# A change to a kernel

A Trainium2 kernel in Tile for eight cores. Each change is traced through the code before it is run; then its result is given, and at the end why.

## The inputs

From the reference program:

~~~python
D_MODEL = 2048
BATCH = 1
SEQ = 256
DEPTH = 2
CHUNK = 64
LEFT_CHUNKS = 8
BAND = (LEFT_CHUNKS + 1) * CHUNK
HEAD_DIM = 128
N_HEADS_TOTAL = D_MODEL // HEAD_DIM
N_HEADS_MEM = 4
N_HEADS_MAIN = N_HEADS_TOTAL - N_HEADS_MEM
W_MAIN = N_HEADS_MAIN * HEAD_DIM
W_MEM = N_HEADS_MEM * HEAD_DIM
N_MEM = 256
D_FF = 4 * D_MODEL
REL_CLIP = 256
Q_BLOCK = 128
N_A = DEPTH // 2
N_B = DEPTH - N_A
EPS = 1e-6
kernel_name = "yoco_chunked_relpos_stickbreaking_memory_block"
_drawn_inputs = setup_float32
def setup_float32(seed: int = 0) -> dict:
    key = jax.random.key(0)
    ks = jax.random.split(key, 16)
    f32 = jnp.float32
    nrm = lambda k, shape, s: jax.random.normal(k, shape, f32) * s
    gain = lambda k, shape: 1.0 + 0.05 * jax.random.normal(k, shape, f32)
    return {
        "x": nrm(ks[0], (BATCH, SEQ, D_MODEL), 1.0),
        "mem": nrm(ks[1], (BATCH, N_MEM, D_MODEL), 1.0),
        "norm_attn": gain(ks[2], (DEPTH, D_MODEL)),
        "norm_mem": gain(ks[3], (DEPTH, D_MODEL)),
        "norm_mlp": gain(ks[4], (DEPTH, D_MODEL)),
        "w_in_a": nrm(ks[5], (N_A, D_MODEL, 3 * W_MAIN + W_MEM), D_MODEL ** -0.5),
        "qk_gain_a": gain(ks[6], (N_A, 2, HEAD_DIM)),
        "rel_bias": nrm(ks[7], (N_A, 2 * REL_CLIP + 1, N_HEADS_MAIN), 0.1),
        "norm_kv": gain(ks[8], (D_MODEL,)),
        "w_kv_shared": nrm(ks[9], (D_MODEL, 2 * W_MAIN), D_MODEL ** -0.5),
        "w_q_b": nrm(ks[10], (N_B, D_MODEL, W_MAIN + W_MEM), D_MODEL ** -0.5),
        "w_mem_kv": nrm(ks[11], (DEPTH, D_MODEL, 2 * W_MEM), D_MODEL ** -0.5),
        "qk_gain_mem": gain(ks[12], (DEPTH, 2, HEAD_DIM)),
        "w_o": nrm(ks[13], (DEPTH, D_MODEL, D_MODEL), D_MODEL ** -0.5),
        "w_mlp_in": nrm(ks[14], (DEPTH, D_MODEL, D_FF), D_MODEL ** -0.5),
        "w_mlp_out": nrm(ks[15], (DEPTH, D_FF, D_MODEL), D_FF ** -0.5),
    }
def setup_float32(seed=0):
    import zlib
    import numpy as np
    out = dict(_drawn_inputs(seed))
    spreads = {}
    factors = {'norm_attn': 3.75,
     'norm_mem': 8.0,
     'qk_gain_a': 5.636,
     'rel_bias': 4.152,
     'norm_kv': 2.882,
     'qk_gain_mem': 8.0}
    for name, (base, spread) in spreads.items():
        noise = np.random.default_rng([zlib.crc32(name.encode()), seed]).standard_normal(out[name].shape)
        drawn = base * np.exp(spread * noise) if base else spread * noise
        out[name] = __import__('jax').numpy.asarray(drawn.astype(out[name].dtype))
    for name, factor in factors.items():
        out[name] = (out[name] * factor).astype(out[name].dtype)
    return out
def setup_inputs():
    return {k: jnp.asarray(v).astype(jnp.bfloat16) for k, v in setup_float32(0).items()}
~~~

## The kernel

This version passes the check below. Parts that the changes do not touch are left out, as marked.

~~~python
import math
import numpy as np
from concourse import mybir
import concourse.bass as bass
ALL = ("core_a", "core_b", "hbm")
RG = [list(range(8))]
NEG = -1.0e30
def input_shard_spec():
    return {
        "norm_mlp": (None, ALL),
        "norm_kv": (ALL,),
        "w_q_b": (None, None, ALL),
        "w_o": (None, None, ALL),
        "w_mlp_in": (None, None, ALL),
        "w_mlp_out": (None, ALL, None),
    }
def kernel(tc, ins, outs):
    nc = tc.nc
    bf = mybir.dt.bfloat16
    f16 = mybir.dt.float16
    f32 = mybir.dt.float32
    A = mybir.ActivationFunctionType
    O = mybir.AluOpType
# ... lines 24 to 36 stand in the diff
        tc.sbuf_pool(name="cst", bufs=1) as cp,
        tc.sbuf_pool(name="mw", bufs=1) as mwp,
        tc.sbuf_pool(name="a4", bufs=11) as a4p,
        tc.sbuf_pool(name="sm", bufs=2) as sp,
        tc.psum_pool(name="pj", bufs=4) as pj,
# ... lines 42 to 47 stand in the diff
        memr = pid >= 6
        c6 = (pid % 6) * 256
# ... lines 50 to 56 stand in the diff
            i = nc.sync.dma_start(out=dst, in_=src) if cond is None else nc.sync.dma_start(out=dst, in_=src, cond=cond)
            if order:
# ... lines 59 to 67 stand in the diff
                if t is tile:
                    after(inst, i, mybir.DependencyClass.Sync)
        def by_role(eng, tile, dst, src_main, src_mem, conds):
            i = eng.dma_start(out=dst, in_=src_main, cond=conds[0])
            j = eng.dma_start(out=dst, in_=src_mem, cond=conds[1])
            tc.declare_no_dep(j.ins, i.ins, reason="only one of the two writes")
            pairs.append((tile, i))
            if eng is nc.sync:
                if order:
                    after(i, order[-1], mybir.DependencyClass.NoSync)
                    after(j, order[-1], mybir.DependencyClass.NoSync)
                order.append(j)
        sp_role = (main, memr)
        act_role = (pida < 6, pida >= 6)
        na, nm_ = ins["norm_attn"], ins["norm_mem"]
        def cols(v):
            return v.rearrange("(k p) -> k p", p=128)
        gsa = cp.tile([32, 128], bf, name="gsa")
# ... lines 86 to 100 stand in the diff
        paced = []
        def slow(dst, src):
            i = load(dst, src)
            paced.append(i)
            if len(paced) > 2:
                after(i, paced[-3], mybir.DependencyClass.Sync)
# ... lines 107 to 114 stand in the diff
        qa, qm = ins["qk_gain_a"], ins["qk_gain_mem"]
        V.memset(gq[1][:], 1.0)
        V.memset(gk[1][:], 1.0)
        for j, g in enumerate((gk, gq)):
            by_role(nc.sync, g[0], g[0][:], qa[0, 1 - j:2 - j, :].partition_broadcast(128), qm[0, 1 - j:2 - j, :].partition_broadcast(128), sp_role)
        S.dma_start(out=rol[:], in_=roles[bass.ds(pida, 1), :, :].rearrange("a p c -> (a p) c"))
        with nc.allow_non_contiguous_dma(reason="bias columns"):
            S.dma_start(out=scr[:, 0:513], in_=ins["rel_bias"][0].rearrange("r h -> h r")[bass.ds((pida % 6) * 2, 2), :])
        H = cp.tile([128, 2, 256], bf, name="H")
        load(H[:], bass.AP(scr, 129, [[1, 128], [520, 2], [1, 256]]))
        by_role(nc.sync, wv0, wv0[:], wia[:, :, bass.ds(c6 + 3072, 256)], wmk[0][:, :, bass.ds(c2 + 512, 256)], sp_role)
        load(gsb[0:16, :], cols(nm_[1]))
        load(gsb[16:20, :], ins["norm_mlp"].rearrange("l (a p) -> (l a) p", p=128))
        load(gsb[20:22, :], cols(ins["norm_kv"]))
# ... lines 129 to 172 stand in the diff
        idb = cp.tile([128, 128], bf, name="idb")
        V.tensor_copy(idb[:], idf[:])
        idh = cp.tile([128, 128], f16, name="idh")
        V.tensor_copy(idh[:], idf[:])
        ones = cp.tile([128, 128], f32, name="ones")
        V.memset(ones[:], 1.0)
        cst = cp.tile([128, 4], f32, name="cst")
        V.memset(cst[:, 0:1], 1e-6)
        V.memset(cst[:, 1:2], -0.5 * math.log(128.0))
        V.memset(cst[:, 2:3], -math.log(128.0))
        EPS, LNS, LN128 = cst[:, 0:1], cst[:, 1:2], cst[:, 2:3]
        gain = cp.tile([128, 56], f32, name="gain")
        def gain_columns(rows, c, n):
            pg = at.tile([128, 32], bf, name="pg", tag="at")
            need(PE.transpose(pg[:, 0:n], rows[:], idb[0:n, 0:n]), rows)
            V.tensor_copy(gain[:, c:c + n], pg[:, 0:n])
        def feat_major(src, g0, name, act=()):
            dst = a4(f16, [128, 16, 128], name)
            for j in range(2):
                ps = pj.tile([128, 8, 128], bf, name="pst", tag="pj")
                for i in range(8):
                    k = j * 8 + i
                    need(PE.transpose(ps[:, i, :], src[:, k * 128:(k + 1) * 128], idb[:]), src)
                if j in act:
                    for i in range(8):
                        k = j * 8 + i
                        S.activation(dst[:, k, :], ps[:, i, :], A.Copy, scale=gain[:, g0 + k:g0 + k + 1])
                else:
                    V.tensor_tensor(dst[:, j * 8:j * 8 + 8, :], ps[:], gain[:, g0 + j * 8:g0 + j * 8 + 8].unsqueeze(2).to_broadcast([128, 8, 128]), O.mult)
            return dst
        def norm_stats(src_ss, scale, name):
            L = sp.tile([128, 1], f32, name="stL")
            S.activation(L[:], src_ss, A.Ln, scale=scale, bias=EPS)
            r = cp.tile([128, 4], f32, name=name)
            S.activation(r[:, 0:1], L[:], A.Exp, scale=-0.5)
            S.activation(r[:, 1:2], L[:], A.Exp, scale=-1.0, bias=LN128)
            V.tensor_scalar(r[:, 2:3], L[:], -0.5, None, O.mult)
            V.tensor_scalar(r[:, 3:4], r[:, 2:3], LNS, None, O.add)
            return r
        junk = a4(bf, [128, 2048], "junk")
        def row_stats(src, name):
            ss = sp.tile([128, 1], f32, name="ss")
            need(S.activation(junk[:], src[:], A.Square, accum_out=ss[:]), src)
            return norm_stats(ss[:], 1.0 / 2048, name)
        def head_ss(ps):
            ss = sp.tile([128, 2], f32, name="hss")
            junk = sp.tile([128, 128], bf, name="junkh")
            for s in range(2):
                S.activation(junk[:], ps[:, s * 128:(s + 1) * 128], A.Square, accum_out=ss[:, s:s + 1])
            return ss
        def head_scale(ss, r2s, lnr):
            L = sp.tile([128, 2], f32, name="hL")
            S.activation(L[:], ss[:], A.Ln, scale=r2s, bias=EPS)
            e = sp.tile([128, 2], f32, name="hE")
            S.activation(e[:], L[:], A.Exp, scale=-0.5, bias=lnr)
            return e
        def scaled_heads(ps, sc, g, name):
            n = sp.tile([128, 256], f32, name=name)
            for s in range(2):
                need(V.scalar_tensor_tensor(n[:, s * 128:(s + 1) * 128], ps[:, s * 128:(s + 1) * 128], sc[:, s:s + 1], g[:], O.mult, O.mult), g)
            return n
        def heads_T(n):
            ps = at.tile([128, 2, 128], f32, name="psT", tag="at")
            for s in range(2):
                PE.transpose(ps[:, s, :], n[:, s * 128:(s + 1) * 128], idf[:])
            return ps
        first_mm, last_mm = [], []
        def project(act, *ws):
            ps = pj.tile([128, 512], f32, name="pspj", tag="pj")
            for i, w in enumerate(ws):
                for k in range(16):
                    m = PE.matmul(ps[:, i * 256:i * 256 + 256], lhsT=act[:, k, :], rhs=w[:, k, :], start=k == 0, stop=k == 15)
                    need(m, w)
            last_mm.append(m)
            return ps
        bias0 = []
        mask1 = cp.tile([128, 2, 256], bf, name="mask1")
        def make_bias():
# ... lines 251 to 257 left out
            for b in range(2):
                t = cp.tile([128, 2, 256], bf, name=f"bias0_{b}")
                n = 128 * (b + 1)
                for s in range(2):
                    V.scalar_tensor_tensor(t[:, s, 0:n], H[:, s, 0:n][:, ::-1], F1, m0f[:, b, 0:n], O.mult, O.add)
                    if b == 0:
                        V.tensor_copy(t[:, s, 128:256], m0f[:, 0, 128:256])
                bias0.append(t)
        def make_mask():
            m1 = a4(f32, [128, 2, 256], "m1")
            G.memset(m1[:], 0.0)
            for b in range(2):
                G.affine_select(out=m1[:, b, :], in_=m1[:, b, :], compare_op=O.is_gt, fill=NEG, base=128 * b, pattern=[[-1, 256]], channel_multiplier=1)
            V.tensor_scalar(mask1[:], m1[:], F1, None, O.mult)
        def gather(t, n, dt, name, b):
            g = a4(dt, [128, 8, n], name)
            with tc.collective(replica_groups=RG, shared_outs=[g[:]], sems=1, stream=b) as cc:
                (rs,) = cc.sems
                inc = cc.remote_dma_broadcast_einops(g[:], t[:], remote_sem=rs, repeat="R p f -> S p R f")
                cc.wait_inc(rs, inc, acquire=[g[:]])
            return g
# ... lines 279 to 285 stand in the diff
            return t[:, :, b * 128:(b + 1) * 128]
        def k0_post(b, ps):
            e = head_scale(head_ss(ps), s2r[b][:, 1:2], s2r[b][:, 2:3])
            return scaled_heads(ps, e, gk[0], "kn")
        def vproj0(b):
            ps = project(s2T[b], wv0)
# ... lines 292 to 304 stand in the diff
        def q_fin(qn):
            pT = heads_T(qn)
            qT = sp.tile([128, 2, 128], f32, name="qT")
            S.copy(qT[:], pT[:])
            return qT
        def softmax0(b, qT):
            sc = at.tile([128, 2, 256], f32, name="sc", tag="at")
            for s in range(2):
                PE.matmul(sc[:, s, :], lhsT=idb[:], rhs=bias0[b][:, s, :], start=True, stop=False)
                PE.matmul(sc[:, s, :], lhsT=qT[:, s, :], rhs=kT[:, s, :], start=False, stop=True)
            nm = sp.tile([128, 2], f32, name="nm")
            V.reduce_max(nm[:], sc[:], axis=X, negate=True)
            ex = sp.tile([128, 2, 256], f32, name="ex")
            l = sp.tile([128, 2], f32, name="l")
            for s in range(2):
                S.activation(ex[:, s, :], sc[:, s, :], A.Exp, bias=nm[:, s:s + 1], accum_out=l[:, s:s + 1])
            rl = sp.tile([128, 2], f32, name="rl")
            V.reciprocal(rl[:], l[:])
            P = sp.tile([128, 2, 256], f16, name="P")
            for s in range(2):
                V.tensor_scalar(P[:, s, :], ex[:, s, :], rl[:, s:s + 1], None, O.mult)
            return [P[:, 0, :], P[:, 1, :]]
        def probs_T(P):
            PT = []
            for s in range(2):
                ps = at.tile([128, 2, 128], f16, name="psP", tag="at")
                for kb in range(2):
                    PE.transpose(ps[:, kb, :], P[s][:, kb * 128:(kb + 1) * 128], idh[:])
                t = sp.tile([128, 2, 128], f16, name=f"PT{s}")
                S.copy(t[:], ps[:])
                PT.append(t)
            return PT
        def values(l, b, PT):
# ... lines 338 to 345 stand in the diff
        def out_proj(l, b, yg):
            ps = pj.tile([128, 2, 128], f32, name="pswo", tag="pj")
            for j in range(2):
                for k in range(16):
                    PE.matmul(ps[:, j, :], lhsT=wo[l][:, k, j * 128:(j + 1) * 128], rhs=yg[:, k // 2, (k % 2) * 128:(k % 2) * 128 + 128], start=k == 0, stop=k == 15)
            V.tensor_tensor(hT[b][:], hT[b][:], ps[:], O.add)
        def send_h(b, cols, name):
            hg = sp.tile([128, len(cols) * 256], f16, name=f"hg{len(cols)}")
            gs = [a4(f16, [128, 8, 256], f"{name}_{i}") for i in range(len(cols))]
            with tc.collective(replica_groups=RG, shared_outs=[g[:] for g in gs], sems=len(cols), stream=b) as cc:
                for i, c in enumerate(cols):
                    for j in range(2):
                        V.tensor_scalar(hg[:, i * 256 + j * 128:i * 256 + (j + 1) * 128], hT[b][:, j, :], gain[:, c + j:c + j + 1], None, O.mult)
                incs = [cc.remote_dma_broadcast_einops(gs[i][:], hg[:, i * 256:(i + 1) * 256], remote_sem=cc.sems[i], repeat="R p f -> S p R f") for i in range(len(cols))]
                for i, inc in enumerate(incs):
                    cc.wait_inc(cc.sems[i], inc, acquire=[gs[i][:]])
            sq = sp.tile([128, 2, 128], f32, name="sq")
            S.activation(sq[:], hT[b][:], A.Square)
            return gs, sq
        def send_ss(b, sq):
            ps = at.tile([128, 1], f32, name="pss", tag="at")
# ... lines 367 to 371 left out
            with tc.collective(replica_groups=RG, shared_outs=[sg[:]], sems=1, stream=2 + b) as cc:
                inc = cc.remote_dma_broadcast_einops(sg[:], st[:], remote_sem=cc.sems[0], repeat="R p f -> S p R f")
                cc.wait_inc(cc.sems[0], inc, acquire=[sg[:]])
            return sg
        def recv_ss(sg):
            ss = sp.tile([128, 1], f32, name="ssr")
            V.reduce_sum(ss[:], sg[:, :, 0], axis=X)
            return ss
        def inv_ms(ss):
            t = sp.tile([128, 1], f32, name="ims")
            V.tensor_scalar(t[:], ss[:], 1.0 / 2048, 1e-6, O.mult, O.add)
            r2 = sp.tile([128, 1], f32, name="r2")
            V.reciprocal(r2[:], t[:])
            return r2
        def mlp_in(l, hg, g, q):
            ps = pj.tile([128, 2, 128], f32, name="psin", tag="pj")
            w = win[l][q]
            for i in range(2):
                for k in range(16):
                    PE.matmul(ps[:, i, :], lhsT=w[:, k, i * 128:i * 128 + 128], rhs=hg[:, k // 2, (k % 2) * 128:(k % 2) * 128 + 128], start=k == 0, stop=k == 15)
            r = sp.tile([128, 2, 128], f32, name="relu")
            S.activation(r[:], ps[:], A.Relu)
            V.scalar_tensor_tensor(g[:, q * 2:q * 2 + 2, :], ps[:], 0.0, r[:], O.max, O.mult)
        def mlp_out(l, g, part, q):
# ... lines 396 to 404 stand in the diff
            o, p = part[:, 2 * q:2 * q + 2, :], ps[:].rearrange("p (a f) -> p a f", a=2)
            if q % 2 == 0:
                S.copy(o, p)
            else:
                V.tensor_copy(o, p)
        def new_g():
            return sp.tile([128, 8, 128], bf, name="g")
        def new_part():
            return a4(bf, [128, 8, 256], "part")
        def exchange(t, b):
            rc = a4(bf, [128, 8, 256], "rc")
            with tc.collective(replica_groups=RG, shared_outs=[rc[:]], sems=1, stream=b) as cc:
                (rs,) = cc.sems
                inc = cc.remote_dma_broadcast_einops(rc[:], t[:], remote_sem=rs, rearrange="R p S f -> S p R f")
                cc.wait_inc(rs, inc, acquire=[rc[:]])
            return rc
        def partial_sum(rc):
            ps = pj.tile([128, 256], f32, name="psrs", tag="pj")
            for r in range(8):
                PE.matmul(ps[:], lhsT=idb[:], rhs=rc[:, r, :], start=r == 0, stop=r == 7)
            return ps
        def inv_ms_rows(ss):
            r2 = inv_ms(ss)
            dg = sp.tile([128, 128], f32, name="dg")
            V.tensor_scalar(dg[:], idf[:], r2[:], None, O.mult)
            pb = at.tile([128, 128], f32, name="psR", tag="at")
            PE.matmul(pb[:], lhsT=ones[:], rhs=dg[:], start=True, stop=True)
            R2 = sp.tile([128, 128], f32, name="R2")
            V.tensor_copy(R2[:], pb[:])
            return R2
        def add_mlp0(b, rc, R2):
            ps = partial_sum(rc)
            t = sp.tile([128, 2, 128], f32, name="mo")
            V.tensor_tensor(t[:], ps[:].rearrange("p (j t) -> p j t", j=2), R2[:].unsqueeze(1).to_broadcast([128, 2, 128]), O.mult)
            V.tensor_tensor(hT[b][:], hT[b][:], t[:], O.add)
        def kview(g):
            return g[:].rearrange("p r (j t) -> p (r j) t", j=2)
        def kqv1(b, hk, ha, sg):
            kp = project(kview(hk), wk1)
            first_mm.append(last_mm[-1])
            hr = norm_stats(recv_ss(sg)[:], 1.0 / 2048, f"hr{b}")
            rf = sp.tile([128, 1], f32, name="rf")
            V.tensor_scalar(rf[:], hr[:, 0:1], F1, None, O.mult)
            rs = sp.tile([128, 1], f32, name="rs")
            V.tensor_scalar(rs[:], rf[:], 128.0 ** -0.5, None, O.mult)
            kn = sp.tile([128, 256], f32, name="kn")
            V.tensor_scalar(kn[:], kp[:, 0:256], hr[:, 0:1], None, O.mult)
            qp = project(kview(ha), wq1)
            e = head_scale(head_ss(qp), hr[:, 1:2], hr[:, 3:4])
            e2 = sp.tile([128, 2], f32, name="e2")
            V.tensor_scalar(e2[:], e[:], F, rs[:], O.mult, O.add)
            pT = heads_T(kn)
            for s in range(2):
# ... lines 458 to 464 stand in the diff
            for s in range(2):
                PE.matmul(z[s][:], lhsT=idb[:], rhs=mask1[:, b, :], start=True, stop=False)
                if b == 0:
                    PE.matmul(z[s][:, 0:128], lhsT=qT[:, s, :], rhs=k1[:, s, 0:128], start=False, stop=False)
                    PE.matmul(z[s][:, 128:256], lhsT=qT[:, s, :], rhs=kTp[:, s, 128:256], start=False, stop=True)
                else:
                    PE.matmul(z[s][:], lhsT=qT[:, s, :], rhs=k1[:, s, :], start=False, stop=True)
            za = [sp.tile([128, 256], f32, name=f"za{s}") for s in range(2)]
            Sc = [sp.tile([128, 256], f32, name=f"Sc{s}") for s in range(2)]
            nm = [sp.tile([128, 1], f32, name=f"nm{s}") for s in range(2)]
            l = [sp.tile([128, 1], f32, name=f"l{s}") for s in range(2)]
            P = [sp.tile([128, 256], f16, name=f"P{s}") for s in range(2)]
            for s in range(2):
                S.activation(za[s][:], z[s][:], A.Abs)
                V.reduce_max(nm[s][:], z[s][:], axis=X)
            for s in range(2):
                S.activation(za[s][:], za[s][:], A.Exp, scale=-1.0)
                V.tensor_scalar(nm[s][:], nm[s][:], FN, None, O.mult)
            for s in range(2):
                S.activation(za[s][:], za[s][:], A.Ln, bias=1.0)
                V.scalar_tensor_tensor(za[s][:], z[s][:], 0.0, za[s][:], O.max, O.add)
                V.tensor_tensor_scan(Sc[s][:, ::-1], za[s][:, ::-1], za[s][:, ::-1], 0.0, O.add, O.max)
                V.scalar_tensor_tensor(Sc[s][:], Sc[s][:], F1N, z[s][:], O.mult, O.add)
            for s in range(2):
                S.activation(za[s][:], Sc[s][:], A.Exp, bias=nm[s][:], accum_out=l[s][:])
                V.tensor_scalar(l[s][:], l[s][:], F, F1, O.mult, O.add)
                V.reciprocal(l[s][:], l[s][:])
                V.tensor_scalar(P[s][:], za[s][:], l[s][:], None, O.mult)
            return P
        def h_rows(b):
            ps = at.tile([128, 2, 128], f32, name="psT", tag="at")
            for j in range(2):
                PE.transpose(ps[:, j, :], hT[b][:, j, :], idf[:])
            t = sp.tile([128, 256], f32, name="htok")
# ... lines 499 to 536 stand in the diff
                    PE.transpose(ps[:, j, :], xs[:, b, j * 128:(j + 1) * 128], idb[:])
# ... lines 538 to 582 stand in the diff
            PTa = probs_T(Pa)
            yga = values(1, 0, PTa)
            add_mlp0(1, rcb, R2b)
            (hkb, hab), sqb = send_h(1, [52, 54], "ha1")
            out_proj(1, 0, yga)
            (ga,), sqa = send_h(0, [50], "hm10")
            sgb = send_ss(1, sqb)
# ... lines 590 to 596 stand in the diff
            for q in range(1, 4):
                mlp_in(1, ga, g, q)
            PTb = probs_T(Pb)
            ygb = values(1, 1, PTb)
            mlp_out(1, g, part, 0)
            mlp_out(1, g, part, 1)
            out_proj(1, 1, ygb)
            (gb,), sqb = send_h(1, [50], "hm11")
            mlp_out(1, g, part, 2)
            sgb = send_ss(1, sqb)
            htb = h_rows(1)
            mlp_out(1, g, part, 3)
            rca = exchange(part, 0)
            r2a = inv_ms(recv_ss(sga))
            r2b = inv_ms(recv_ss(sgb))
            g, part = new_g(), new_part()
            def finish(b, rc, r2, ht):
                ps = partial_sum(rc)
                o = sp.tile([128, 256], bf, name="o")
                V.scalar_tensor_tensor(o[:], ps[:], r2[:], ht[:], O.mult, O.add)
                og = gather(o, 256, bf, f"og{b}", b)
# ... lines 618 to 626 left out
~~~

## The check

Each version is built for the chip and then run in the instruction-level simulator with its race detector on. The run must end, and the outputs must be finite and agree with the reference within bounds. A version can fail by a data race, a semaphore race, a deadlock, NaN or inf, wrong values, a read of memory that it has not written, or a refusal by the build. The simulator fills memory that was never written with NaN and refuses most reads of bytes that still belong to an earlier tile. Tile gives a tile its slot at its first write; tiles of one tag take their slots in the order in which the code first writes them, while other ready work may be reordered; a deadlock over slots is found when the kernel is built.

## Change 1, to the kernel above

~~~diff
--- before.py
+++ after.py
@@ -24,13 +24,17 @@
     X = mybir.AxisListType.X
     V, S, PE, G = nc.vector, nc.scalar, nc.tensor, nc.gpsimd
     out = outs[0][0]
-    tab = np.zeros((8, 128, 4), np.float32)
+    tab = np.zeros((8, 128, 8), np.float32)
     for c in range(8):
         f = 1.0 if c >= 6 else 0.0
         tab[c, :, 0] = f
         tab[c, :, 1] = 1.0 - f
         tab[c, :, 2] = -(1.0 - f)
         tab[c, :, 3] = -f
+        tab[c, :, 4] = 1.0 if c == 6 else 0.0
+        tab[c, :, 5] = 1.0 if c == 7 else 0.0
+        tab[c, :, 6] = 1.0 if c < 4 else 0.0
+        tab[c, :, 7] = 0.0 if c < 4 else 1.0
     roles = nc.inline_tensor(tab, "roles")
     scr = nc.dram_tensor("relscr", [2, 520], bf)
     with (
@@ -42,6 +46,9 @@
         tc.psum_pool(name="at", bufs=4) as at,
     ):
         S.preload_act_table_set("natural_log_exp_and_others")
+        xin, memin = ins["x"][0], ins["mem"][0]
+        xt = [a4p.tile([128, 2048], bf, name=f"x_{b}", tag="a4") for b in range(2)]
+        first_load = nc.sync.dma_start(out=xt[0][:], in_=xin[0:128, :])
         pid = nc.sync.partition_id()
         pida = nc.scalar.partition_id()
         main = pid < 6
@@ -50,7 +57,7 @@
         c2 = (pid % 2) * 256
         def a4(dt, shape, name):
             return a4p.tile(shape, dt, name=name, tag="a4")
-        order = []
+        order = [first_load]
         def after(i, j, kind):
             tc.add_manual_dep(i.ins, j.ins.name, mybir.DependencyInfo(kind, mybir.DependencyReason.DATA), reason="load order")
         def load(dst, src, cond=None):
@@ -59,9 +66,7 @@
                 after(i, order[-1], mybir.DependencyClass.NoSync)
             order.append(i)
             return i
-        xin, memin = ins["x"][0], ins["mem"][0]
         s2 = [a4(bf, [128, 2048], f"s2_{b}") for b in range(2)]
-        xt = [a4(bf, [128, 2048], f"x_{b}") for b in range(2)]
         pairs = []
         def need(inst, tile):
             for t, i in pairs:
@@ -86,15 +91,14 @@
         gsb = cp.tile([24, 128], bf, name="gsb")
         by_role(S, gsa, gsa[16:32, :], cols(na[0]), cols(nm_[0]), act_role)
         S.dma_start(out=gsa[0:16, :], in_=cols(na[0]))
-        rol = cp.tile([128, 4], f32, name="rol")
-        F, F1, F1N, FN = rol[:, 0:1], rol[:, 1:2], rol[:, 2:3], rol[:, 3:4]
+        rol = cp.tile([128, 8], f32, name="rol")
+        F, F1, F1N, FN, F6, F7, FK, FV = (rol[:, i:i + 1] for i in range(8))
         wia = ins["w_in_a"][0].rearrange("(k p) n -> p k n", p=128)
         wmk = [ins["w_mem_kv"][l].rearrange("(k p) n -> p k n", p=128) for l in range(2)]
         wks = ins["w_kv_shared"].rearrange("(k p) n -> p k n", p=128)
         def wtile(name, slot, shape=(128, 16, 256)):
             return mwp.tile(list(shape), bf, name=name, tag=f"w{slot}")
         wk0, wv0, wq0 = wtile("wk0", 0), wtile("wv0", 1), wtile("wq0", 2)
-        wk1, wv1 = wtile("wk1", 3), wtile("wv1", 4)
         wo, win, wout = {}, {}, {}
         wo[0] = wtile("wo0", 5)
         win[0] = [wtile(f"win0_{i}", 6 + i) for i in range(4)]
@@ -107,8 +111,7 @@
         by_role(nc.sync, s2[0], s2[0][:], xin[0:128, :], memin[0:128, :], sp_role)
         by_role(nc.sync, s2[1], s2[1][:], xin[128:256, :], memin[128:256, :], sp_role)
         by_role(nc.sync, wk0, wk0[:], wia[:, :, bass.ds(c6 + 1536, 256)], wmk[0][:, :, bass.ds(c2, 256)], sp_role)
-        for b in range(2):
-            load(xt[b][:], xin[b * 128:(b + 1) * 128, :])
+        load(xt[1][:], xin[128:256, :])
         load(wq0[:], wia[:, :, bass.ds(pid * 256 + (pid // 6) * 3072, 256)])
         gq = [cp.tile([128, 128], bf, name=f"gq{l}") for l in range(2)]
         gk = [cp.tile([128, 128], bf, name=f"gk{l}") for l in range(2)]
@@ -129,44 +132,52 @@
         load(gsb[22:24, :], cols(na[1])[bass.ds(pid * 2, 2), :])
         xs = cp.tile([128, 2, 256], bf, name="xs")
         load(xs[:], xin.rearrange("(b p) d -> p b d", p=128)[:, :, bass.ds(pid * 256, 256)])
-        for j, g in enumerate((gk, gq)):
-            load(g[1][:], qm[1, 1 - j:2 - j, :].partition_broadcast(128), cond=memr)
-        by_role(nc.sync, wk1, wk1[:], wks[:, :, bass.ds(c6, 256)], wmk[1][:, :, bass.ds(c2, 256)], sp_role)
-        by_role(nc.sync, wv1, wv1[:], wks[:, :, bass.ds(c6 + 1536, 256)], wmk[1][:, :, bass.ds(c2 + 512, 256)], sp_role)
+        load(gk[1][:], qm[1, 1:2, :].partition_broadcast(128), cond=pid < 4)
+        load(gq[1][:], qm[1, 0:1, :].partition_broadcast(128), cond=memr)
+        memt = [a4(bf, [128, 2048], f"mem_{b}") for b in range(2)]
+        for b in range(2):
+            load(memt[b][:], memin[b * 128:(b + 1) * 128, :])
+        wpre = wtile("wpre", 3, (128, 16, 128))
+        with nc.allow_non_contiguous_dma(reason="one head of columns"):
+            load(wpre[:], wmk[1][:, :, bass.ds(pid * 128, 128)])
         def load_wo(l):
             w = ins["w_o"][l].rearrange("(k p) n -> p k n", p=128)
             for h in range(2):
                 slow(wo[l][:, h * 8:h * 8 + 8, :], w[:, h * 8:h * 8 + 8, :])
-        def load_win(l):
+        def load_win(l, parts=range(4)):
             wi = ins["w_mlp_in"][l].rearrange("(k p) n -> p k n", p=128)
-            for i in range(4):
+            for i in parts:
                 for h in range(2):
                     slow(win[l][i][:, h * 8:h * 8 + 8, :], wi[:, h * 8:h * 8 + 8, i * 256:i * 256 + 256])
-        def load_wout(l, parts=range(4)):
+        def load_wout(l):
             wu = ins["w_mlp_out"][l].rearrange("(k p) n -> p k n", p=128)
-            for i in parts:
+            for i in range(4):
                 for h in range(2):
                     slow(wout[l][i][:, h * 4:h * 4 + 4, :], wu[:, h * 4:h * 4 + 4, i * 512:i * 512 + 512])
         load_wo(0)
         load_win(0)
         wout[0] = [wtile(f"wout0_{i}", (10, 11, 0, 1)[i], (128, 8, 512)) for i in range(4)]
         load_wout(0)
+        wk1, wv1 = wtile("wk1", 3), wtile("wv1", 4)
+        for t, o in ((wk1, 0), (wv1, 1536)):
+            for h in range(2):
+                slow(t[:, h * 8:h * 8 + 8, :], wks[:, h * 8:h * 8 + 8, bass.ds(c6 + o, 256)])
         wq1 = wtile("wq1", 2)
         for h in range(2):
             slow(wq1[:, h * 8:h * 8 + 8, :], ins["w_q_b"][0].rearrange("(k p) n -> p k n", p=128)[:, h * 8:h * 8 + 8, :])
         wo[1] = wtile("wo1", 5)
         load_wo(1)
-        def later_loads(behind):
+        def held_loads(fn, behind):
             n = len(order)
-            win[1] = [wtile(f"win1_{i}", 6 + i) for i in range(4)]
-            load_win(1)
+            fn()
+            if behind is not None:
+                after(order[n], behind, mybir.DependencyClass.Sync)
+        def load_win1(parts):
+            win.setdefault(1, []).extend(wtile(f"win1_{i}", 6 + i) for i in parts)
+            load_win(1, parts)
+        def load_wout1():
             wout[1] = [wtile(f"wout1_{i}", (10, 11, 0, 1)[i], (128, 8, 512)) for i in range(4)]
-            load_wout(1, (0,))
-            after(order[n], behind, mybir.DependencyClass.Sync)
-        def last_loads(behind):
-            n = len(order)
-            load_wout(1, (1, 2, 3))
-            after(order[n], behind, mybir.DependencyClass.Sync)
+            load_wout(1)
         idf = cp.tile([128, 128], f32, name="idf")
         G.memset(idf[:], 0.0)
         G.affine_select(out=idf[:], in_=idf[:], compare_op=O.not_equal, fill=1.0, base=0, pattern=[[-1, 128]], channel_multiplier=1)
@@ -279,7 +290,7 @@
         kT = cp.tile([128, 2, 256], f32, name="kT0")
         v0 = cp.tile([128, 2, 256], f16, name="v0")
         kTp = cp.tile([128, 2, 256], f32, name="kTp")
-        vp = cp.tile([128, 2, 256], f16, name="vp")
+        vp = cp.tile([128, 2, 2, 128], f16, name="vp")
         k1 = cp.tile([128, 2, 256], f32, name="kT1")
         v1 = cp.tile([128, 2, 256], f16, name="v1")
         def blk(t, b):
@@ -292,13 +303,47 @@
             V.tensor_scalar(v0[:, b, :], ps[:, 0:256], s2r[b][:, 0:1], None, O.mult)
         def kv0_fin(b, kn):
             S.copy(blk(kT, b), heads_T(kn)[:])
-        def pre_post(b, ps):
-            e = head_scale(head_ss(ps), s2r[b][:, 1:2], s2r[b][:, 2:3])
-            kn = scaled_heads(ps, e, gk[1], "kn")
-            V.tensor_scalar(vp[:, b, :], ps[:, 256:512], s2r[b][:, 0:1], F, O.mult, O.mult)
-            return kn
-        def pre_fin(b, kn):
-            V.tensor_scalar(blk(kTp, b), heads_T(kn)[:], F, None, O.mult)
+        def pre_project(mT):
+            ps = pj.tile([128, 2, 128], f32, name="pspr", tag="pj")
+            for b in range(2):
+                for k in range(16):
+                    PE.matmul(ps[:, b, :], lhsT=mT[b][:, k, :], rhs=wpre[:, k, :], start=k == 0, stop=k == 15)
+            return ps
+        def pre_send(ps, mr):
+            ss = sp.tile([128, 2], f32, name="pss2")
+            jk = sp.tile([128, 128], bf, name="junkh")
+            e = sp.tile([128, 2], f32, name="pe2")
+            L = sp.tile([128, 2], f32, name="pL2")
+            for b in range(2):
+                S.activation(jk[:], ps[:, b, :], A.Square, accum_out=ss[:, b:b + 1])
+            for b in range(2):
+                S.activation(L[:, b:b + 1], ss[:, b:b + 1], A.Ln, scale=mr[b][:, 1:2], bias=EPS)
+            for b in range(2):
+                S.activation(e[:, b:b + 1], L[:, b:b + 1], A.Exp, scale=-0.5, bias=mr[b][:, 2:3])
+            kvp = sp.tile([128, 256], f16, name="kvp")
+            for b in range(2):
+                t = sp.tile([128, 1], f32, name="prv")
+                V.tensor_scalar(t[:], mr[b][:, 0:1], FV, None, O.mult)
+                sc = sp.tile([128, 1], f32, name="prs")
+                V.tensor_scalar(sc[:], e[:, b:b + 1], FK, t[:], O.mult, O.add)
+                V.scalar_tensor_tensor(kvp[:, b * 128:b * 128 + 128], ps[:, b, :], sc[:], gk[1][:], O.mult, O.mult)
+            return gather(kvp, 256, f16, "kvpg", 4)
+        def pre_recv(kg):
+            kg = kg[:].rearrange("p r (b d) -> p r b d", b=2)
+            ks = sp.tile([128, 2, 2, 128], f16, name="ks")
+            t = sp.tile([128, 2, 2, 128], f16, name="kst")
+            V.tensor_scalar(t[:], kg[:, 2:4], F7, None, O.mult)
+            V.scalar_tensor_tensor(ks[:], kg[:, 0:2], F6, t[:], O.mult, O.add)
+            t = sp.tile([128, 2, 2, 128], f16, name="kst")
+            V.tensor_scalar(t[:], kg[:, 6:8], F7, None, O.mult)
+            V.scalar_tensor_tensor(vp[:], kg[:, 4:6], F6, t[:], O.mult, O.add)
+            return ks
+        def pre_T(ks):
+            ps = at.tile([128, 2, 256], f16, name="psK", tag="at")
+            for s in range(2):
+                for b in range(2):
+                    PE.transpose(ps[:, s, b * 128:(b + 1) * 128], ks[:, s, b, :], idh[:])
+            S.copy(kTp[:], ps[:])
         def q0_post(b, ps):
             e = head_scale(head_ss(ps), xr[b][:, 1:2], xr[b][:, 3:4])
             return scaled_heads(ps, e, gq[0], "qn")
@@ -338,8 +383,10 @@
             py = at.tile([128, 2, 128], f32, name="psY", tag="at")
             for s in range(2):
                 for kb in range(2):
-                    vt = v0 if l == 0 else (vp if (b == 0 and kb == 1) else v1)
-                    PE.matmul(py[:, s, :], lhsT=vt[:, kb, s * 128:(s + 1) * 128], rhs=PT[s][:, kb, :], start=kb == 0, stop=kb == 1)
+                    vt = (v0 if l == 0 else v1)[:, kb, s * 128:(s + 1) * 128]
+                    if l == 1 and b == 0 and kb == 1:
+                        vt = vp[:, s, kb, :]
+                    PE.matmul(py[:, s, :], lhsT=vt, rhs=PT[s][:, kb, :], start=kb == 0, stop=kb == 1)
             y = sp.tile([128, 256], f16, name="y")
             V.tensor_copy(y[:], py[:])
             return gather(y, 256, f16, f"yg{l}{b}", b)
@@ -396,9 +443,10 @@
             ps = pj.tile([128, 512], f32, name="psou", tag="pj")
             w = wout[l][q]
             if l == 0:
-                for i in range(4):
-                    for k in range(8):
-                        PE.matmul(ps[:, i * 128:(i + 1) * 128], lhsT=w[:, k, i * 128:(i + 1) * 128], rhs=g[:, k, :], start=k == 0, stop=k == 7)
+                for ks in ((range(6), range(6, 8)) if q == 0 else (range(8),)):
+                    for i in range(4):
+                        for k in ks:
+                            PE.matmul(ps[:, i * 128:(i + 1) * 128], lhsT=w[:, k, i * 128:(i + 1) * 128], rhs=g[:, k, :], start=k == 0, stop=k == 7)
             else:
                 for k in range(8):
                     PE.matmul(ps[:], lhsT=g[:, k, :], rhs=w[:, k, :], start=k == 0, stop=k == 7)
@@ -458,7 +506,7 @@
                 V.scalar_tensor_tensor(k1[:, s, b * 128:(b + 1) * 128], pT[:, s, :], F1, kTp[:, s, b * 128:(b + 1) * 128], O.mult, O.add)
             qn = scaled_heads(qp, e2, gq[1], "qn")
             vps = project(kview(hk), wv1)
-            V.scalar_tensor_tensor(v1[:, b, :], vps[:, 0:256], rf[:], vp[:, b, :], O.mult, O.add)
+            V.scalar_tensor_tensor(v1[:, b, :].rearrange("p (s d) -> p s d", s=2), vps[:, 0:256].rearrange("p (s d) -> p s d", s=2), rf[:], vp[:, :, b, :], O.mult, O.add)
             return q_fin(qn)
         def stick1(b, qT):
             z = [at.tile([128, 256], f32, name=f"z{s}", tag="at") for s in range(2)]
@@ -499,38 +547,37 @@
             V.tensor_copy(t[:], ps[:])
             return t
         with tc.manual_schedule(engines={mybir.EngineType.PE, mybir.EngineType.DVE, mybir.EngineType.Activation}):
-            s2T, s2r, xT, xr, preT, hT = [], [], [], [], [], []
+            s2T, s2r, xT, xr, hT = [], [], [], [], []
             gain_columns(gsa, 0, 32)
+            xT.append(feat_major(xt[0], 0, "xT0"))
+            xr.append(row_stats(xt[0], "xr0"))
             s2T.append(feat_major(s2[0], 16, "s2T0"))
             s2r.append(row_stats(s2[0], "s2r0"))
             s2T.append(feat_major(s2[1], 16, "s2T1"))
             s2r.append(row_stats(s2[1], "s2r1"))
             kp0 = project(s2T[0], wk0)
-            xT.append(feat_major(xt[0], 0, "xT0"))
             kn0 = k0_post(0, kp0)
             kp1 = project(s2T[1], wk0)
-            xr.append(row_stats(xt[0], "xr0"))
             xT.append(feat_major(xt[1], 0, "xT1", act=(1,)))
             kn1 = k0_post(1, kp1)
             kv0_fin(0, kn0)
             qp0 = project(xT[0], wq0)
             xr.append(row_stats(xt[1], "xr1"))
+            qn0 = q0_post(0, qp0)
             kv0_fin(1, kn1)
-            qn0 = q0_post(0, qp0)
             qp1 = project(xT[1], wq0)
             make_bias()
             qT0 = q_fin(qn0)
             qn1 = q0_post(1, qp1)
+            vproj0(0)
             P0 = softmax0(0, qT0)
             qT1 = q_fin(qn1)
-            vproj0(0)
+            vproj0(1)
             P1 = softmax0(1, qT1)
-            vproj0(1)
             gain_columns(gsb, 32, 24)
+            mT = [feat_major(memt[0], 32, "mT0")]
+            mr = [row_stats(memt[0], "mr0")]
             PT0 = probs_T(P0)
-            preT.append(feat_major(s2[0], 32, "preT0"))
-            yg0 = values(0, 0, PT0)
-            PT1 = probs_T(P1)
             for b in range(2):
                 ps = at.tile([128, 2, 128], bf, name="psx", tag="at")
                 for j in range(2):
@@ -538,45 +585,46 @@
                 t = cp.tile([128, 2, 128], f32, name=f"hT{b}")
                 V.tensor_copy(t[:], ps[:])
                 hT.append(t)
+            yg0 = values(0, 0, PT0)
+            PT1 = probs_T(P1)
+            mT.append(feat_major(memt[1], 32, "mT1"))
             yg1 = values(0, 1, PT1)
-            pp0 = project(preT[0], wk1, wv1)
-            knp0 = pre_post(0, pp0)
-            preT.append(feat_major(s2[1], 32, "preT1"))
+            mr.append(row_stats(memt[1], "mr1"))
+            pp = pre_project(mT)
+            kg = pre_send(pp, mr)
             make_mask()
             out_proj(0, 0, yg0)
             (ga,), sqa = send_h(0, [48], "hm00")
-            pre_fin(0, knp0)
             out_proj(0, 1, yg1)
             (gb,), sqb = send_h(1, [48], "hm01")
-            pp1 = project(preT[1], wk1, wv1)
             sga = send_ss(0, sqa)
             sgb = send_ss(1, sqb)
-            knp1 = pre_post(1, pp1)
             g, part = new_g(), new_part()
-            mlp_in(0, ga, g, 0)
-            pre_fin(1, knp1)
-            for q in range(1, 4):
+            for q in range(4):
                 mlp_in(0, ga, g, q)
             mlp_out(0, g, part, 0)
+            mlp_out(0, g, part, 1)
+            ks = pre_recv(kg)
             R2a = inv_ms_rows(recv_ss(sga))
-            mlp_out(0, g, part, 1)
-            R2b = inv_ms_rows(recv_ss(sgb))
             mlp_out(0, g, part, 2)
+            pre_T(ks)
             mlp_out(0, g, part, 3)
             rca = exchange(part, 0)
             g, part = new_g(), new_part()
             mlp_in(0, gb, g, 0)
             mlp_in(0, gb, g, 1)
+            R2b = inv_ms_rows(recv_ss(sgb))
             add_mlp0(0, rca, R2a)
             (hk, ha), sqa = send_h(0, [52, 54], "ha0")
+            held_loads(lambda: load_win1((0, 1)), None)
             mlp_in(0, gb, g, 2)
             sga = send_ss(0, sqa)
             mlp_in(0, gb, g, 3)
             mlp_out(0, g, part, 0)
             qTa = kqv1(0, hk, ha, sga)
-            later_loads(first_mm[0])
+            held_loads(lambda: load_win1((2, 3)), first_mm[0])
+            Pa = stick1(0, qTa)
             mlp_out(0, g, part, 1)
-            Pa = stick1(0, qTa)
             mlp_out(0, g, part, 2)
             mlp_out(0, g, part, 3)
             rcb = exchange(part, 1)
@@ -590,7 +638,7 @@
             hta = h_rows(0)
             sga = send_ss(0, sqa)
             qTb = kqv1(1, hkb, hab, sgb)
-            last_loads(first_mm[1])
+            held_loads(load_wout1, first_mm[1])
             g, part = new_g(), new_part()
             mlp_in(1, ga, g, 0)
             Pb = stick1(1, qTb)
~~~

### Trace

1. The diff in order.
 - `tab`/`rol` widen from 4 to 8 columns: F6, F7, FK, FV are added.
 - `xt[0]` is loaded first, before the partition ids are read; `order` starts with that load.
 - The old loop of `xt` loads leaves only the load of `xt[1]`; `wk1`/`wv1` move later, behind `wout0`, still in slots 3 and 4.
 - `gk[1]` loads under `pid < 4`. New `memt` (tag a4) and `wpre` (slot 3, half size).
 - `load_win`/`load_wout` take other parts; `later_loads`/`last_loads` become `held_loads`.
 - `vp` is reshaped to [128,2,2,128]. New `pre_project`, `pre_send` (stream 4), `pre_recv`, `pre_T`; new `sp` tags `pss2`, `pe2`, `pL2`, `prv`, `prs`, `kvp`, `ks`, `kst`.
 - `values`, the V line of `kqv1`, the first `mlp_out` loop order and the schedule change.

2. Roles. `wpre` reads columns `pid * 128`, width 128; the last core ends at 1024 = 2*W_MEM. Cores 0–3 hold K heads 0–3, cores 4–7 V heads 0–3. FK is 1 for `c < 4`, FV is 1 otherwise. Core 6 needs heads 0,1: `kg[:, 0:2]` and `kg[:, 4:6]` by F6. Core 7 needs 2,3: `kg[:, 2:4]` and `kg[:, 6:8]` by F7. Main cores get zeros. These agree.

3. Scaling. Does V get a K gain? `V.memset(gk[1][:], 1.0)` stands on cores 4–7, where the conditional load is skipped, so V is scaled by `mr[b][:, 0:1]` alone. On K cores the load of `qm[1, 1:2, :]` replaces the ones, and `kqv1` never reads `gk[1]`. The norm columns are 32 to 47, from `nm_[1]`, written by `gain_columns(gsb, 32, 24)` before `mT0`. This closes.

4. Layouts. `kvp` holds (b, d); the gathered view is `p r b d`, with r as head. So `vp[:, s, kb, :]` and `vp[:, :, b, :]` are right. `psK` is [128,2,256] f16, 1 KiB, within one bank; every transpose has 128 elements, an even count. `S.copy(kTp[:], ps[:])` writes all of `kTp` before `kqv1(0)` reads it. Operand shapes match and each DVE instruction has at most one PSUM tensor input.

5. Weight slots on the sync queue. `wk1` in slot 3 waits for `pre_project`, whose inputs `memt`, `wpre` and `gsb` are loaded earlier on the same queue. `wq1` waits for `qp1`; `wo1` for `out_proj(0, 1, yg1)`. `win1_0` and `win1_1` wait for `mlp_in(0, gb, g, 0)` and `(…, 1)`, traced above them. Parts 2 and 3 follow `mlp_in(0, gb, g, 3)`; `wout1` follows the last layer-0 `mlp_out`. No load waits on a consumer that needs a later load. `win.setdefault(1, []).extend(...)` yields four tiles before `mlp_in(1, …, 2)`. With `None`, `order[n]` is not read.

6. a4 slots, 11. First writes: `x_0`, `s2_0`, `s2_1`, `x_1`, `mem_0`, `mem_1`, then `xT0`, `junk`, `s2T0`, `s2T1`, `xT1`: exactly 11. The next tiles reuse `x_0`, `s2_0`, `s2_1`, released after their transposes and statistics, since no `preT` reads `s2` any more. Around the exchange, `yg00`, `yg01`, `kvpg`, `m1`, `hm00`, `hm01` and `part` stay below 11. No slot cycle is seen.

7. PSUM. `xT1` needs two `pj` slots while `kp1` holds one: three of four. `pspr` is read out by `pre_send` in program order before later projections need its slot. `psK` is released by the copy in `pre_T`. No cycle.

8. SBUF space: does the growth fit? New `sp` tags, bufs=2: `kvp` 512, `ks` 1024, `kst` 1024 bytes, so 5120 over two buffers, plus small ones. No `sp` tag is removed. The total is close, so bytes are added. `name` acts as the tag in `cst`, since both `t` tiles of `bias0_{b}` must live together with bufs=1.
 - `mw`: slots 0..11 of 8192 = 98304. `a4`: 11 × 4096 = 45056. Together 143360.
 - `cst`: gsa, gsb 512; gq, gk 1024; H, xs 2048; idf, idb, idh, ones 1536; gain, cst, rol 272; eight statistics tiles 128; mask1 1024; bias0 2048; kT0, v0 3072; kTp, vp 3072; kT1, v1 3072; hT 2048. Sum 19856.
 - `sp` large tags: junkh 256; kn, qn, qT 3072; ex 2048; P 1024; PT0, PT1 1024; y 512; hg1, hg2 1536; sq 1024; relu 1024; g 2048; dg, R2 1024; mo 1024; za 2048; Sc 2048; P0, P1 1024; htok 1024; o 512. Sum 22272. The new ones add 2560: 24832, doubled 49664.
 - `sp` small tags: about 168 bytes without padding, doubled 336 (`st` and `sg` are left out; 36 bytes are taken for both).

9. Total: 143360 + 19856 + 49664 + 336 = 213216 bytes. The Trainium skill's SBUF page gives 224 KiB less 16 KiB of DMA scratch, about 208 KiB, which is 212992 bytes. The total is over by 224 bytes before any padding. With small tiles rounded to 32 bytes it is about 214600, over by about 1600. The left-out lines can only add tiles. Before the change the same sum is about 208000, or about 209100 padded: it fits, which agrees with the passing version.

10. Could the pools shrink? `wk1`, `wv1` share existing slots, `memt` shares a4, and `vp` keeps 1024 bytes. Nothing printed returns the 5 KiB.

11. Remaining places. The `mlp_out` reorder for `q == 0` closes each of four column groups in one bank in two visits. Within `range(6)`, each group's `start` at k == 0 clears the `has_written` bits of the whole bank. After the start of group 3, groups 0 to 2 have clear bits on their columns? On the PSUM page a `first_mm` clears the whole 2 KiB bank on the written quadrants, so group 0's k = 6, issued after, overwrites its partial sum instead of adding. Groups 1 and 2 likewise; only group 3 keeps its bits. In the old order each group finished before the next `start`, so it was safe. That is a second fault, on a chip certain in value: columns 0 to 383 of the q = 0 block keep only k = 6, 7, for both token blocks.

12. Ranking. The interleaved accumulation in step 11 is certain from the printed flags on every schedule and on a chip gives finite wrong sums, provided the kernel builds. The space sum in step 9 would stop the build first, but its margin is only 224 to about 1600 bytes in 213000 and rests on a limit stated as approximate and on how the builder packs tags. The overwrite depends on none of that: three quarters of a block lose six of eight terms, which go into `hT` through `add_mlp0`. The forecast is wrong values, with a refusal for space as the second possibility.

Verdict before the run: it gives wrong values (chance of passing: 4 in 100).

### Result

The version was refused by the build.

~~~text
ValueError: Not enough space for pool "sm" with 50.0625 kb per partition, max_allocated=0 in MemoryType.SB. There was 48.3125 kb per partition left
Pool allocated at kernel.py:51
~~~

## Trying a fix

Steps 8 and 9 found it: `sm` asks 50.0625 kb where 48.3125 are left, 1792 bytes short. Dropping `kst` returns 2048 by accumulating inside `ks` and `vp`. Step 11 found the interleaved `start` flags for `q == 0`; that line goes back to finishing each column group.

~~~diff
--- before.py
+++ after.py
@@ -332,10 +332,8 @@
             kg = kg[:].rearrange("p r (b d) -> p r b d", b=2)
             ks = sp.tile([128, 2, 2, 128], f16, name="ks")
-            t = sp.tile([128, 2, 2, 128], f16, name="kst")
-            V.tensor_scalar(t[:], kg[:, 2:4], F7, None, O.mult)
-            V.scalar_tensor_tensor(ks[:], kg[:, 0:2], F6, t[:], O.mult, O.add)
-            t = sp.tile([128, 2, 2, 128], f16, name="kst")
-            V.tensor_scalar(t[:], kg[:, 6:8], F7, None, O.mult)
-            V.scalar_tensor_tensor(vp[:], kg[:, 4:6], F6, t[:], O.mult, O.add)
+            V.tensor_scalar(ks[:], kg[:, 2:4], F7, None, O.mult)
+            V.scalar_tensor_tensor(ks[:], kg[:, 0:2], F6, ks[:], O.mult, O.add)
+            V.tensor_scalar(vp[:], kg[:, 6:8], F7, None, O.mult)
+            V.scalar_tensor_tensor(vp[:], kg[:, 4:6], F6, vp[:], O.mult, O.add)
             return ks
         def pre_T(ks):
@@ -444,8 +442,7 @@
             w = wout[l][q]
             if l == 0:
-                for ks in ((range(6), range(6, 8)) if q == 0 else (range(8),)):
-                    for i in range(4):
-                        for k in ks:
-                            PE.matmul(ps[:, i * 128:(i + 1) * 128], lhsT=w[:, k, i * 128:(i + 1) * 128], rhs=g[:, k, :], start=k == 0, stop=k == 7)
+                for i in range(4):
+                    for k in range(8):
+                        PE.matmul(ps[:, i * 128:(i + 1) * 128], lhsT=w[:, k, i * 128:(i + 1) * 128], rhs=g[:, k, :], start=k == 0, stop=k == 7)
             else:
                 for k in range(8):
~~~

`sm` falls to 48.0625 kb, leaving 0.25 kb. The in-place form reads and writes the same elements, as `za` already does, with the same f16 rounding. No `start` now falls between the terms of another column group. The remaining risk is what the build refusal hid: the new gather on stream 4, the later weight loads and slot order. None shows a cycle, so a pass is likelier than not. Chance of passing: 75 in 100.

The patched version passed the check.

The run confirms that `sm` fits without `kst` and that the patched version passes the check; it was not run on a chip. The patch cures the space fault and keeps the memory split over the cores. It gives up the temporary beside `ks` and `vp`, and the split `k` order in `mlp_out` for `q == 0`. No run tested that second hunk alone, so the need for it is not proven.

## Why change 1 failed

As the message shows, a pool's whole size must fit in what the other pools leave. Each tag counts `bufs` times, whether or not its tiles are live together, and small tiles count 32 bytes each. Before the change the same count gives 45824 bytes for `sm`, which fits; the eight new tags add 5440, and no `sp` tag was retired to pay for them.

On a chip. The build refuses this version, so no program exists and nothing reaches a chip.

The trace in hindsight. Step 12 went wrong. Steps 8 and 9 reached the cause and found the total over by 224 bytes, and "about 1600" when rounded. Yet step 12 set this aside because its margin "rests on a limit stated as approximate and on how the builder packs tags", and ranked the value fault above it although it also said the space sum "would stop the build first". Both sums were over the limit, so there was no fitting case to weigh.

The padding could have been settled too. Tile pads a small SBUF tile to 32 bytes, and the 23 visible small tags plus the left-out `st` and `sg` make 25, hence 51264 bytes for `sm`. The true excess is about 190 bytes more than the rounded figure.

Step 10 asked for the whole 5 KiB back, although only the excess had to go. The patched version finds enough in one tag, because `ks` and `vp` can each hold their own partial result.

Step 11 agrees with what the Trainium skill's PSUM page says of `first_mm`: with `start=k == 0` in the split loop, later groups clear earlier groups' bits. The build's refusal kept that loop from running, and the patched version no longer has it, so no run shows its effect.

To carry over. When a change adds tiles to a pool in a nearly full SBUF, add up every tag of every pool times its `bufs` with 32-byte rounding. If the rounded total is over the limit, rank the build's refusal ahead of any fault in values.
